# A change to a kernel

A Trainium2 kernel in raw Bass. Each change is traced through the code before it is run; then its result is given, and at the end why.

## The inputs

From the reference program:

~~~python
D_MODEL = 1024
BATCH = 1
SEQ = 128
DEPTH = 1
DEC_BATCH = 1
DEC_SEQ = 128
PAST_LEN = 128
GRID_W = 64
N_HEADS_A = 8
HEAD_DIM_A = 64
D_A = N_HEADS_A * HEAD_DIM_A
WIN_ROWS = 8
WIN_COLS = 16
Q_COL_BLOCK = 16
K_COL_BLOCK = 2 * WIN_COLS
CTX_Q_BLOCK = 128
D_CONV = 512
CONV_WIDTH = 31
N_HEADS_M = 4
HEAD_DIM_M = 128
D_M = N_HEADS_M * HEAD_DIM_M
N_GATE_M = 4 * N_HEADS_M
CHUNK = 64
N_EXPERTS = 32
TOP_K = 4
D_EXPERT = 1024
SWIGLU_ALPHA = 1.702
SWIGLU_LIMIT = 7.0
MOE_BLOCK = 128
N_IN = 3 * D_A + 2 * D_CONV + 4 * D_M + N_GATE_M + 3 * D_MODEL
GATE_OFF = 3 * D_A + 2 * D_CONV + 4 * D_M
RMS_EPS = 1e-6
LN_EPS = 1e-5
kernel_name = 'hybrid_natten_conformer_mlstm_moe_step'
~~~

The reference program's inputs, by name, type and shape:

~~~text
x_prompt: float32 [1, 128, 1024]
x_sample: float32 [1, 128, 1024]
cache_k: float32 [1, 1, 128, 8, 64]
cache_v: float32 [1, 1, 128, 8, 64]
state_C: float32 [1, 1, 2, 4, 128, 128]
state_n: float32 [1, 1, 2, 4, 128]
state_m: float32 [1, 1, 2, 4]
c: float32 [1, 1024]
c_ctx: float32 [1024]
norm1_g: float32 [1, 1024]
w_mod: float32 [1, 1024, 6144]
b_mod: float32 [1, 6144]
w_in: float32 [1, 1024, 7696]
b_in: float32 [1, 7696]
rpb: float32 [1, 8, 15, 31]
w_dw: float32 [1, 31, 512]
b_dw: float32 [1, 512]
cln_g: float32 [1, 512]
cln_b: float32 [1, 512]
mnorm_g: float32 [1, 512]
w_pa: float32 [1, 512, 1024]
w_pc: float32 [1, 512, 1024]
w_pm: float32 [1, 512, 1024]
w_out: float32 [1, 1024, 1024]
norm2_g: float32 [1, 1024]
w_router: float32 [1, 1024, 32]
b_router: float32 [1, 32]
w_gu: float32 [1, 32, 1024, 2048]
b_gu: float32 [1, 32, 2048]
w_down: float32 [1, 32, 1024, 1024]
b_down: float32 [1, 32, 1024]
final_g: float32 [1024]
~~~

## The kernel

This version passes the check below. Parts that the changes do not touch are left out, as marked.

~~~python
from contextlib import ExitStack
import numpy as np
import concourse.bass as bass
from concourse import mybir
F32 = mybir.dt.float32
I32 = mybir.dt.int32
U32 = mybir.dt.uint32
ALU = mybir.AluOpType
ACT = mybir.ActivationFunctionType
AX = mybir.AxisListType.X
P = 128
D = 1024
KD = D // P
L = 128
TOK = 2 * L
GRID_W = 64
NH, HD = 8, 64
MH = 4
WIN_ROWS, WIN_COLS = 8, 16
RPB_ROWS, RPB_COLS = 2 * WIN_ROWS - 1, 2 * WIN_COLS - 1
CONV_W = 31
PAD = CONV_W // 2
NE, TOPK = 32, 4
SLOTS = 64
MAX_PASS = NE + TOK * TOPK // SLOTS
# ... lines 26 to 31 left out
CHUNK = 4096
RING = 6
# ... lines 34 to 62 left out
T_ALL = T_BEFORE + NE
N_TAB = T_ALL + 1
ACT_BLOCKS = 6
def hybrid_layer(nc, trunk_w, w_gu, w_down, x_t, params, w_gate, b_gate, m_init, k_ctx_t, v_ctx,
                 c_init_t, rpb, w_router, b_router, b_gu, b_down,
                 y_t, k_new_t, v_new_t, c_new, n_new, m_new):
    with ExitStack() as ctx:
# ... lines 70 to 73 left out
        ring = sb("ring", [P, RING, CHUNK])
# ... lines 75 to 79 left out
        rstd = sb("rstd", [P, TOK])
        ident = sb("ident", [P, P])
        ones = sb("ones", [P, P])
        strict = sb("strict", [P, P])
        iota = sb("iota", [P, TOK + 1])
# ... lines 85 to 88 left out
        wgate = sb("wgate", [P, KD, 16])
        bgate = sb("bgate", [MH, 4])
        minit = sb("minit", [MH, 2])
        kctx = sb("kctx", [P, 4, L])
        vctx = sb("vctx", [P, NH * HD])
        cinit = sb("cinit", [P, 2, MH, P + 1])
        abias = sb("abias", [P, NH, L])
# ... lines 96 to 104 left out
        bank = [ctx.enter_context(nc.psum_tensor(f"bank{i}", [P, 512], F32)) for i in range(8)]
        def carve(base, at, shape, parts=P):
# ... lines 107 to 113 left out
        def carve_all(base, what):
            out, at = {}, 0
# ... lines 116 to 134 left out
        mod_rows = [work[:, at:at + 512] for at in (2048, 1536, 2048)]
# ... lines 136 to 138 left out
        c_out = abias[:, :, :].rearrange("p (h e) k -> p h e k", h=MH)
        sm = carve_all(small, [("amax", [NH, 2]), ("aneg", [NH, 2]), ("asum", [NH, 2]), ("arec", [NH, 2]),
                               ("cols", [10, MH]), ("em", [4, MH]), ("wsrc", [MH, 2]), ("den", [4]),
                               ("hsum", [8]), ("hvar", [8]), ("mlast", [2], MH)])
        sig_gate = zblocks("ka", 8)
        mo = carve_all(zf, [("h_tok", [2, D]), ("gath", [512]), ("xg", [4, 2, SLOTS]), ("glu", [512]), ("lin", [512]),
                            ("sig", [512]), ("act", [512]), ("actt", [4, 2, SLOTS]), ("y", [512]),
                            ("selt", [2, 2, L]), ("sel", [2, SLOTS]), ("selz", [2, 3 * SLOTS]), ("esel", [SLOTS], NE)])
        bgu = mf[0:NE, :]
        bdn = abias[0:NE, :, :].rearrange("p a b -> p (a b)")
        rt = carve_all(work, [("lg", [2, NE]), ("top", [2, 8]), ("idxf", [2, 8]), ("ex", [2, TOPK]),
                              ("neg", [2]), ("sum", [2]), ("oh", [2 * TOPK, NE]),
                              ("ohg", [2 * TOPK, NE]), ("picked", [2, NE]), ("posm", [2, NE + 1]),
                              ("gm", [2, NE + 1]), ("cmp", [3], NE), ("np", [1], NE), ("pinc", [1], NE),
                              ("past", [MAX_PASS + 1], NE), ("tabf", [N_TAB], 1), ("brt", [NE], 1), ("brs", [2, NE], 1), ("lt", [TOK]),
                              ("wrs", [2 * KD, NE])])
        wrt = cinit[:, :, :, :].rearrange("p a b c -> p (a b c)")[:, 0:KD * NE].rearrange(
            "p (k e) -> p k e", k=KD)
        idx = sb("idx", [P, 2, 8], U32)
        def pcol(name, i=0, n=1):
            return par[:, PC[name] + i:PC[name] + i + n]
        def per_stream(v):
            return v.rearrange("p k (s t) -> p (k s) t", s=2)
        def over(v, n):
            return v.unsqueeze(2).to_broadcast([v.shape[0], v.shape[1], n])
        chunk_in = [sem(f"chunk_in{i}") for i in range(RING)]
        S = {}
        def S_(names):
            for n in names.split():
                S[n] = sem(n)
        S_("chunk_used x_in par_in gatew_in mrow_in kctx_in vctx_in cinit_in rpb_in bgu_in router_in bdn_in")
        S_("ones_made consts_made pads_made squared ssq var root cond_sig cond_ready mod_summed mod_kept mod_turned "
           "mod_made h_ready bias_turned bias_ready")
        S_("block_made proj_kept gates_summed gates_kept cg_sig glu_done f_abs f_exp f_log rows_ready w_ready "
           "km_scaled cols_turned cols_kept em_ready conv_step conv_sum conv_sq conv_sqsum conv_var conv_root "
           "conv_lin conv_sig yc_ready va_turned va_kept v_turned v_kept")
        S_("scored exp_in exp_done probs_ready probs_turned pt_kept attended att_kept")
        S_("spread decayed keyed ptm_ready summed inter_made inter_kept kw_ready state_made state_kept ns_made "
           "hm_var hm_root hm_ready hm_turned om_sig ym_ready")
        S_("gate_made merge_made gate_sig merge_read mixed h2_turned h2_kept out_made wrs_ready shift_summed brs_ready zeroed raw_logits lt_ready h2_scaled h2_first h2_last logits_made top_made top_exp picked_made gm_made "
# ... lines 179 to 185 stand in the diff
                n[0] += 1
                ins.then_inc(S[name], 1)
                eng.wait_ge(S[name], n[0])
            return link
        def arrived(eng, c):
            eng.wait_ge(chunk_in[c % RING], 16 * (c // RING + 1))
        def expert_slot(j):
            return (N_TRUNK + j) % RING
        def expert_arrived(eng, j, e):
            before = len([c for c in range(N_TRUNK) if c % RING == expert_slot(j)])
# ... lines 196 to 201 stand in the diff
            if u % 4 == 3:
                eng.wait_ge(S["chunk_used"], C_MERGE + 3 * (u // 8) + (u % 8) // 4 + 1)
            else:
                eng.wait_ge(S["gate_made"], 3 * (u // 4) + u % 4 + 1)
# ... lines 206 to 210 left out
        def table(eng, at, lo, hi):
            return eng.value_load(tab[0:1, bass.ds(at, 1)], min_val=lo, max_val=hi)
        block = ctx.enter_context(nc.Block())
        @block.sync
# ... lines 215 to 222 stand in the diff
                    sp.wait_ge(S["chunk_used"], r * RING + (s + 1 - RING))
                    sp.dma_start(ring[:, s, :], trunk_w[bass.ds(r * RING + s, 1)].rearrange(
                        "o p n -> (o p) n")).then_inc(chunk_in[s], 16)
            for c in range(rounds * RING, N_TRUNK):
                sp.wait_ge(S["chunk_used"], c - RING + 1)
                sp.dma_start(ring[:, c % RING, :], trunk_w[c]).then_inc(chunk_in[c % RING], 16)
            def expert_chunk(e, j):
# ... lines 230 to 233 left out
                return w[bass.ds(e, 1), bass.ds(j * n * P, n * P), :].rearrange("o (k p) n -> p (o k) n", p=P)
            def slot(j):
                n = KD // GU_CHUNKS if j < GU_CHUNKS else KD // DN_CHUNKS
                return ring[:, expert_slot(j), :].rearrange("p (k n) -> p k n", k=n)
            for j in range(RING):
                sp.wait_ge(S["chunk_used"], N_TRUNK - RING + j + 1)
                sp.dma_start(slot(j), expert_chunk(0, j)).then_inc(chunk_in[expert_slot(j)], 16)
            sp.wait_ge(S["table_made"], 1)
            with sp.Fori(1, NE) as e:
                before = table(sp, e + T_BEFORE, 1, MAX_PASS)
                for j in range(RING):
                    sp.wait_ge(S["chunk_used"], before * RING + (N_TRUNK - RING + j + 1))
                    sp.dma_start(slot(j), expert_chunk(e, j)).then_inc(chunk_in[expert_slot(j)], 16)
        @block.gpsimd
        def _(pool):
            link = linker(pool, "pool_step")
            link(pool.memset(ident[:, :], 0.0))
            link(pool.affine_select(out=ident[:, :], in_=ident[:, :], compare_op=ALU.not_equal, fill=1.0,
# ... lines 252 to 257 left out
            for r in range(2):
                link(pool.affine_select(out=mirror[:, :], in_=mirror[:, :], compare_op=ALU.not_equal, fill=1.0,
                                        base=-(2 * r * GRID_W + GRID_W - 1), pattern=[[1, P]], channel_multiplier=1))
            link(pool.memset(strict[:, :], 1.0))
            link(pool.affine_select(out=strict[:, :], in_=strict[:, :], compare_op=ALU.is_gt, fill=0.0,
# ... lines 263 to 271 left out
            half = WIN_COLS // 2
            for r in range(2):
                m = amask[r * GRID_W:(r + 1) * GRID_W, :].rearrange("p (r c) -> p r c", r=2)
                low, high = m[:, :, 0:GRID_W - WIN_COLS], m[:, :, WIN_COLS:GRID_W]
                link(pool.affine_select(out=low, in_=low, compare_op=ALU.is_ge, fill=FAR, base=half,
                                        pattern=[[0, 2], [1, GRID_W - WIN_COLS]], channel_multiplier=-1))
                link(pool.affine_select(out=high, in_=high, compare_op=ALU.is_ge, fill=FAR,
                                        base=half - 1 - WIN_COLS,
                                        pattern=[[0, 2], [-1, GRID_W - WIN_COLS]], channel_multiplier=1))
            pool.iota(iota[:, :], pattern=[[1, TOK + 1]], base=0, channel_multiplier=0,
                      allow_small_or_imprecise_dtypes=True).then_inc(S["consts_made"], 1)
        @block.scalar
        def _(act):
# ... lines 285 to 302 stand in the diff
            def square(t):
                func(h[:, 2 * t:2 * t + 2, :], x[:, 2 * t:2 * t + 2, :], ACT.Square).then_inc(S["squared"], 1)
            act.wait_ge(S["x_in"], 16)
# ... lines 306 to 309 left out
            cond_in = pcol("cond", 0, 2 * KD).rearrange("p (k s) -> p k s", k=KD)
            func(cond[:, :, 0:2], cond_in, ACT.Sigmoid).then_inc(S["cond_sig"], 1)
            norm_root(1)
            def keep_mod(g):
# ... lines 314 to 316 left out
                func(mod_rows[g], mod_bank[g][:, :], ACT.Copy).then_inc(S["mod_kept"], 1)
            keep_mod(0)
            def keep_proj(i):
                act.wait_ge(S["chunk_used"], C_PROJ[i] + 1)
                for b in range(4):
                    func(z[:, 4 * i + b, :], bank[2 * (i % 2) + b // 2][:, (b % 2) * TOK:(b % 2 + 1) * TOK],
                         ACT.Identity, bias=pcol("b_in", 4 * i + b)).then_inc(S["proj_kept"], 1)
# ... lines 324 to 328 left out
            act.wait_ge(S["mrow_in"], 32)
            for q in range(4):
                func(gates[:, q, :], bank[6][32 * q:32 * q + MH, 0:TOK], ACT.Identity,
                     bias=bgate[:, q:q + 1]).then_inc(S["gates_kept"], 1)
# ... lines 333 to 337 left out
            for d in range(2):
                func(rows["w"][:, d, :], negm[:, d, L:TOK], ACT.Exp, bias=minit[:, d:d + 1]
# ... lines 340 to 346 left out
            act.dma_start(k_new_t, z[:, Z["ka"]:Z["ka"] + 4, 0:L]).then_inc(S["kv_stored"], 16)
            act.dma_start(v_new_t, z[:, Z["va"]:Z["va"] + 4, 0:L]).then_inc(S["kv_stored"], 16)
            act.wait_ge(S["va_turned"], 1)
            act.wait_ge(S["glu_done"], 1)
            for s in range(2):
                func(va_tok[:, s, :], bank[6 + s][:, :], ACT.Copy).then_inc(S["va_kept"], 1)
# ... lines 353 to 359 left out
            def exponentials(i):
# ... lines 361 to 364 left out
                func(att["p"][:, i % 2, 0:L], b[:, 0:L], ACT.Exp, scale=ATT_SCALE, bias=sm["aneg"][:, i, 0:1],
                     accum_out=sm["asum"][:, i, 0:1]).then_inc(S["exp_done"], 1)
                func(att["p"][:, i % 2, L:3 * L], b[:, L:3 * L], ACT.Exp, scale=ATT_SCALE,
                     bias=sm["aneg"][:, i, 1:2], accum_out=sm["asum"][:, i, 1:2]).then_inc(S["exp_done"], 1)
# ... lines 369 to 375 left out
            func(zblocks("km"), zblocks("km"), ACT.Copy, scale=M_SCALE).then_inc(S["km_scaled"], 1)
# ... lines 377 to 387 left out
            act.wait_ge(S["kv_stored"], 32)
            act.wait_ge(S["attended"], NH)
# ... lines 390 to 398 left out
            func(sm["em"], sm["cols"][:, 4:8, :], ACT.Exp, scale=-1.0).then_inc(S["em_ready"], 1)
            act.wait_ge(S["conv_var"], 1)
            func(rstd[:, :], rstd[:, :], ACT.Sqrt).then_inc(S["conv_root"], 1)
            merge_gate(2)
            act.wait_ge(S["att_kept"], NH // 2)
            act.wait_ge(S["mod_turned"], 3)
            for i in range(MH):
# ... lines 406 to 408 left out
                for q in range(4):
                    func(ml["decay"][:, q, :], bank[4][:, q * L:(q + 1) * L], ACT.Exp,
                         bias=sm["cols"][:, q, i:i + 1]).then_inc(S["decayed"], 1)
# ... lines 412 to 414 left out
                for d in range(2):
                    func(ml["inter"][:, d, 1, :], bank[0][:, d * (P + 1):(d + 1) * (P + 1)], ACT.Copy,
                         scale=sm["cols"][:, 8 + d, i:i + 1]).then_inc(S["inter_kept"], 1)
# ... lines 418 to 423 left out
                func(c_out[:, i, :, :], bank[3][:, 0:2 * P].rearrange("p (a b) -> p a b", a=2), ACT.Copy
                     ).then_inc(S["state_kept"], 1)
                func(n_out[:, i * P:(i + 1) * P], bank[3][0:2, TOK:TOK + P], ACT.Copy).then_inc(S["state_kept"], 1)
# ... lines 427 to 429 left out
            act.dma_start(c_new, c_out).then_inc(S["state_stored"], 16)
            act.dma_start(n_new, n_out).then_inc(S["state_stored"], 16)
            act.dma_start(m_new, sm["mlast"]).then_inc(S["state_stored"], 16)
# ... lines 433 to 435 left out
            func(sm["hvar"], sm["hvar"], ACT.Sqrt).then_inc(S["hm_root"], 1)
# ... lines 437 to 440 left out
            act.wait_ge(S["state_stored"], 48)
            act.dma_start(bdn, b_down).then_inc(S["bdn_in"], 16)
            act.wait_ge(S["hm_ready"], 1)
            func(sm["hvar"], sm["hvar"], ACT.Sqrt)
# ... lines 445 to 447 left out
            act.dma_start(bgu, b_gu).then_inc(S["bgu_in"], 16)
            norm_root(2)
            func(sm["em"], sm["em"], ACT.Exp, scale=-1.0)
            for k in range(ACT_BLOCKS):
                act.wait_ge(S["h2_scaled"], k // 4 + 1)
                for s in range(2):
                    hs = h[:, k, s * L:(s + 1) * L]
# ... lines 455 to 463 stand in the diff
                func(rt["ex"][:, s, :], rt["top"][:, s, 0:TOPK], ACT.Exp, bias=rt["neg"][:, s:s + 1],
                     accum_out=rt["sum"][:, s:s + 1]).then_inc(S["top_exp"], 1)
            def keep(out, in_, name):
                func(out, in_, ACT.Copy).then_inc(S[name], 1)
            def by_half(b):
                return bank[b][:, :].rearrange("p (j h c) -> p j h c", j=4, h=2)
# ... lines 470 to 502 stand in the diff
        def _(dve):
            link = linker(dve, "dve_step")
            def rstd_from(src, count, eps, ready, root, n):
                dve.tensor_scalar(rstd[:, :], src, 1.0 / count, eps, ALU.mult, ALU.add).then_inc(S[ready], 1)
                dve.wait_ge(S[root], n)
                link(dve.reciprocal(rstd[:, :], rstd[:, :]))
            def mod_group(g):
                dve.wait_ge(S["mod_turned"], g + 1)
                made = turn_bank[g][:, :].rearrange("p (j q c) -> p j q c", j=4, q=4)[:, :, :, 0:2]
                to = mod[:, 16 * g:16 * g + 16, :].rearrange("p (q j) s -> p j q s", q=4)
                bias = pcol("b_mod", 16 * g, 16).rearrange("p (q j) -> p j q", q=4)
                for j in range(4):
                    ins = dve.tensor_tensor(to[:, j, :, :], made[:, j, :, :], over(bias[:, j, :], 2), ALU.add)
                    ins.then_inc(S["mod_made"], 1)
                dve.wait_ge(S["mod_made"], 4 * g + 4)
                if g != 1:
                    i = g // 2
                    link(dve.scalar_tensor_tensor(gain[:, i, :, :], mod[:, 24 * i + 8:24 * i + 16, :], 1.0,
                                                  over(pcol(("norm1", "norm2")[i], 0, KD), 2), ALU.add, ALU.mult))
            def first_norm():
                dve.wait_ge(S["ssq"], 1)
                rstd_from(bank[4][:, 0:TOK], D, RMS_EPS, "var", "root", 1)
                link(dve.tensor_tensor(h[:, :, :], x[:, :, :],
                                       rstd[:, :].unsqueeze(1).to_broadcast([P, KD, TOK]), ALU.mult))
# ... lines 527 to 530 left out
            def modulate(which, k, s):
                hs = h[:, k, s * L:(s + 1) * L]
                return dve.tensor_scalar(hs, hs, gain[:, which, k, s:s + 1], mod[:, 24 * which + k, s:s + 1],
                                         ALU.mult, ALU.add)
            dve.memset(ones[:, :], 1.0).then_inc(S["ones_made"], 1)
# ... lines 536 to 539 left out
            dve.tensor_tensor(cond[:, :, 0:2], cond[:, :, 0:2],
                              pcol("cond", 0, 2 * KD).rearrange("p (k s) -> p k s", k=KD), ALU.mult
# ... lines 542 to 544 left out
            for q in range(2):
                dve.scalar_tensor_tensor(abias[:, 4 * q:4 * q + 4, :],
                                         bank[6 + q][:, :].rearrange("p (a b) -> p a b", a=4), 1.0 / ATT_SCALE,
                                         amask[:, :].unsqueeze(1).to_broadcast([P, 4, L]), ALU.mult, ALU.add
# ... lines 549 to 581 left out
            for b in range(4):
                dve.tensor_scalar(accs[b], conv_in(b, 0), pcol("w_dw", b * CONV_W), pcol("b_dw", b),
                                  ALU.mult, ALU.add).then_inc(S["conv_step"], 1)
# ... lines 585 to 628 left out
            for b in range(4):
                dve.tensor_scalar(acc[:, b, :], acc[:, b, :], pcol("cln_g", b), pcol("cln_b", b),
                                  ALU.mult, ALU.add).then_inc(S["conv_lin"] if b == 3 else S["conv_step"], 1)
            mod_group(1)
            mod_group(2)
            def merge(u):
# ... lines 635 to 640 left out
                else:
                    link(dve.tensor_tensor(sg, sg, pr, ALU.mult))
                    dve.tensor_tensor(merged[:, b, :], merged[:, b, :], sg, ALU.add).then_inc(S["merge_read"], 1)
# ... lines 644 to 693 left out
            link(dve.tensor_reduce(sm["hvar"], sq, AX, ALU.add))
            dve.tensor_scalar(sm["hvar"], sm["hvar"], 1.0 / P, LN_EPS, ALU.mult, ALU.add).then_inc(S["hm_var"], 1)
            dve.wait_ge(S["hm_root"], 1)
            link(dve.reciprocal(sm["hvar"], sm["hvar"]))
            dve.tensor_tensor(hv, hv, over(sm["hvar"], P), ALU.mult).then_inc(S["hm_ready"], 1)
            dve.wait_ge(S["hm_turned"], 1)
            dve.wait_ge(S["om_sig"], 1)
            for i in range(MH):
                om = branch_out["m"][:, i, :]
                ins = dve.scalar_tensor_tensor(om, bank[4 + i // 2][:, (i % 2) * TOK:(i % 2 + 1) * TOK],
                                               pcol("mnorm", i), om, ALU.mult, ALU.mult)
# ... lines 705 to 708 left out
            for s in range(2):
                dve.tensor_tensor(rt["wrs"][:, s * KD:(s + 1) * KD, :], wrt, over(gain[:, 1, :, s], NE), ALU.mult
                                  ).then_inc(S["wrs_ready"], 1)
            dve.wait_ge(S["shift_summed"], 1)
            dve.tensor_tensor(rt["brs"], bank[6][0:1, 0:2 * NE].rearrange("p (s e) -> p s e", s=2),
                              rt["brt"].unsqueeze(1).to_broadcast([1, 2, NE]), ALU.add).then_inc(S["brs_ready"], 1)
            dve.memset(rt["gm"], 0.0)
            dve.memset(rt["posm"], 0.0)
            link(dve.memset(mo["selz"], 0.0))
            dve.memset(mo["selt"], 0.0).then_inc(S["selt_kept"], 1)
            dve.memset(mo["y"], 0.0).then_inc(S["y_kept"], 1)
            def add_gated(part, t):
                for k in range(2 * t, 2 * t + 2):
                    for s in range(2):
                        at = (k % 2) * TOK + s * L
                        ins = dve.scalar_tensor_tensor(x[:, k, s * L:(s + 1) * L], bank[4 + t][:, at:at + L],
                                                       mod[:, part + k, s:s + 1], x[:, k, s * L:(s + 1) * L],
                                                       ALU.mult, ALU.add)
# ... lines 727 to 734 left out
            rstd_from(bank[4][:, 0:TOK], D, RMS_EPS, "var", "root", 2)
            dve.wait_ge(S["raw_logits"], 1)
            dve.tensor_tensor(rt["lt"], bank[5][:, 0:TOK], rstd[:, :], ALU.mult).then_inc(S["lt_ready"], 1)
            dve.wait_ge(S["mixed"], 4)
            for half in range(2):
                dve.tensor_tensor(h[:, 4 * half:4 * half + 4, :], x[:, 4 * half:4 * half + 4, :],
# ... lines 741 to 747 stand in the diff
            for s in range(2):
                ins = dve.max_index(idx[:, s, :], rt["top"][:, s, :], rt["lg"][:, s, :])
            link(ins)
            link(dve.tensor_copy(rt["idxf"], idx[:, :, :]))
            for s in range(2):
                ins = dve.tensor_tensor(rt["oh"][:, TOPK * s:TOPK * s + TOPK, :],
                                        iota[:, 0:NE].unsqueeze(1).to_broadcast([P, TOPK, NE]),
                                        over(rt["idxf"][:, s, 0:TOPK], NE), ALU.is_equal)
            link(ins)
            for s in range(2):
                dve.tensor_reduce(rt["picked"][:, s, :], rt["oh"][:, TOPK * s:TOPK * s + TOPK, :].rearrange(
                    "p k e -> p e k"), AX, ALU.add).then_inc(S["picked_made"], 1)
# ... lines 760 to 763 left out
                for s in range(2):
                    ins = modulate(1, k, s)
                ins.then_inc(S["h2_last"], 1)
# ... lines 767 to 773 stand in the diff
                    dve.tensor_scalar(mo["sel"][:, s, :], iota[:, bass.ds(base + 1, SLOTS)],
                                      rt["posm"][:, s, bass.ds(e, 1)], None, ALU.is_equal
                                      ).then_inc(S["sel_ready"], 1)
                dve.tensor_copy(mo["esel"], ident[0:NE, bass.ds(e, 1)].to_broadcast([NE, SLOTS])
# ... lines 778 to 788 stand in the diff
            link(dve.reciprocal(rt["sum"], rt["sum"]))
            for s in range(2):
                ins = dve.tensor_scalar(rt["ex"][:, s, :], rt["ex"][:, s, :], rt["sum"][:, s:s + 1], None, ALU.mult)
            link(ins)
            for s in range(2):
                ins = dve.tensor_tensor(rt["ohg"][:, TOPK * s:TOPK * s + TOPK, :],
                                        rt["oh"][:, TOPK * s:TOPK * s + TOPK, :], over(rt["ex"][:, s, :], NE), ALU.mult)
            link(ins)
            for s in range(2):
                ins = dve.tensor_reduce(rt["gm"][:, s, 0:NE], rt["ohg"][:, TOPK * s:TOPK * s + TOPK, :].rearrange(
                    "p k e -> p e k"), AX, ALU.add)
# ... lines 800 to 806 stand in the diff
            dve.tensor_copy(tab[:, :], rt["tabf"]).then_inc(S["table_made"], 1)
            def gate_selected(n, e):
                dve.wait_ge(S["sel_ready"], n * 2 + 2)
                for s in range(2):
                    dve.tensor_scalar(mo["selz"][:, s, SLOTS:2 * SLOTS], mo["sel"][:, s, :],
                                      rt["gm"][:, s, bass.ds(e, 1)], None, ALU.mult).then_inc(S["selg_ready"], 1)
            dve.wait_ge(S["gm_made"], 1)
            gate_selected(0, 0)
            dve.wait_ge(S["table_made"], 1)
            n_pass = table(dve, T_ALL, NE, MAX_PASS)
            STEPS = 2
            with dve.Fori(0, n_pass) as n:
                dve.wait_ge(S["gathered"], n + 1)
# ... lines 820 to 822 left out
                select(e_next, table(dve, n + 1 + T_BASE, 0, TOK - SLOTS))
                dve.wait_ge(S["chunk_used"], n * RING + (N_TRUNK + GU_CHUNKS))
                dve.tensor_scalar(mo["glu"], bank[5][:, :], LIMIT, None, ALU.min).then_inc(S["glu_ready"], 1)
                dve.tensor_scalar(mo["lin"], bank[6][:, :], LIMIT, -LIMIT, ALU.min, ALU.max
                                  ).then_inc(S["dve_pass"], 1)
                dve.wait_ge(S["sig_ready"], n + 1)
                dve.tensor_tensor(mo["sig"], mo["sig"], mo["glu"], ALU.mult).then_inc(S["dve_pass"], 1)
                dve.wait_ge(S["dve_pass"], n * STEPS + STEPS)
                dve.scalar_tensor_tensor(mo["act"], mo["lin"], 1.0, mo["sig"], ALU.add, ALU.mult
# ... lines 832 to 847 stand in the diff
                for k in range(KD):
                    if k % 2 == 0:
                        pe.wait_ge(S["squared"], 4 * (n - 1) + k // 2 + 1)
                    ins = pe.matmul(to, ones[:, :], h[:, k, :], start=k == 0, stop=k == KD - 1)
                ins.then_inc(S["ssq"], 1)
            def trunk_chunk(c, k):
                return ring[:, c % RING, :].rearrange("p (k n) -> p k n", k=k)
            def product(c, b, src, to, h_blocks=False):
                w = trunk_chunk(c, KD)
                for k in range(KD):
                    if h_blocks:
                        pe.wait_ge(S["h_ready"], 2 * k + 2)
                    ins = pe.matmul(to, w[:, k, b * P:(b + 1) * P], src[:, k, :], start=k == 0, stop=k == KD - 1)
                return ins
            def product4(c, src, to):
                arrived(pe, c)
                for b in range(4):
                    ins = product(c, b, src, to(b))
# ... lines 866 to 880 left out
            def mod_turn(g):
                pe.wait_ge(S["mod_kept"], g + 1)
                for j in range(4):
                    ins = pe.transpose(turn_bank[g][:, j * P:(j + 1) * P], mod_rows[g][:, j * P:(j + 1) * P], ident[:, :])
# ... lines 885 to 904 left out
            pe.wait_ge(S["rpb_in"], 64)
# ... lines 906 to 910 left out
            pe.wait_ge(S["gatew_in"], 16)
# ... lines 912 to 952 left out
            def attend(i):
# ... lines 954 to 957 left out
                to = bank[(i // 2) % 2][o:o + HD, :]
# ... lines 959 to 964 left out
            pe.wait_ge(S["kctx_in"], 16)
            pe.wait_ge(S["vctx_in"], 16)
# ... lines 967 to 977 left out
            pe.wait_ge(S["exp_done"], 2 * NH)
            pe.wait_ge(S["pt_kept"], NH)
            pe.wait_ge(S["att_kept"], NH // 2)
# ... lines 981 to 1068 left out
            pe.wait_ge(S["cinit_in"], 16)
# ... lines 1070 to 1091 left out
            for i in range(MH):
                for s in range(2):
                    at = (i % 2) * TOK + s * L
                    ins = pe.transpose(bank[4 + i // 2][:, at:at + L], hm[:, s, i, :], ident[:, :])
# ... lines 1096 to 1123 left out
                    q = k % 4
                    ins = pe.matmul(bank[5][NE * q:NE * (q + 1), s * L:(s + 1) * L], rt["wrs"][:, s * KD + k, :],
                                    x[:, k, s * L:(s + 1) * L], start=k < 4, stop=k >= 4)
            ins.then_inc(S["raw_logits"], 1)
# ... lines 1128 to 1164 stand in the diff
                    for f in range(2):
                        ins = pe.matmul(bank[4][f * SLOTS:(f + 1) * SLOTS, :], mo["sel"][:, s, :],
                                        mo["h_tok"][:, s, f * 512:(f + 1) * 512], start=s == 0, stop=s == 1)
                ins.then_inc(S["gathered"], 1)
            def turn4(to, src, name):
# ... lines 1170 to 1207 stand in the diff
                    for i in range(2):
                        k = 2 * j + i
                        for u in range(2):
                            for f in range(2):
                                at = u * D + f * 512
                                ins = pe.matmul(bank[5 + u][f * SLOTS:(f + 1) * SLOTS, :],
# ... lines 1214 to 1238 stand in the diff
                    expert_arrived(pe, GU_CHUNKS + j, e)
                    w = trunk_chunk(expert_slot(GU_CHUNKS + j), 4)
                    for i in range(4):
                        for f in range(2):
                            ins = pe.matmul(bank[7][f * SLOTS:(f + 1) * SLOTS, :], mo["actt"][:, i, j, :],
                                            w[:, i, f * 512:(f + 1) * 512], start=False, stop=j + i == 4)
# ... lines 1245 to 1253 stand in the diff
                if k % 2:
                    ins.then_inc(S["acc_turned"], 1)
            norm_sum(3, bank[0][:, 0:TOK])
# ... lines 1257 to 1261 left out
def pack(a):
    dA, dC, dM = NH * HD, 4 * P, MH * P
    sizes = [("qa", dA), ("ka", dA), ("va", dA), ("cu", dC), ("cg", dC), ("qm", dM), ("km", dM), ("vm", dM),
             ("om", dM), ("gate", 16), ("ga", D), ("gc", D), ("gm", D)]
    w_in, b_in = a["w_in"][0], a["b_in"][0]
    w, b, at = {}, {}, 0
    for name, n in sizes:
        w[name], b[name] = w_in[:, at:at + n], b_in[at:at + n]
        at += n
# ... lines 1271 to 1277 left out
    for br in BRANCHES:
        trunk += [_chunks(w["g" + br]), _chunks(a["w_p" + br][0], D)]
    trunk.append(_chunks(a["w_out"][0]))
    params = {
        "norm1": _blocks(a["norm1_g"][0]), "norm2": _blocks(a["norm2_g"][0]), "final": _blocks(a["final_g"]),
        "b_mod": _blocks(a["b_mod"][0]),
        "b_in": np.concatenate([_blocks(b[n]) for n in PROJ + ["g" + br for br in BRANCHES]], axis=1),
# ... lines 1285 to 1287 left out
        "cond": np.stack([_blocks(a["c_ctx"]), _blocks(a["c"][0])], axis=2).reshape(P, -1),
    }
    x_all = np.concatenate([a["x_prompt"][0], a["x_sample"][0]], axis=0)
    c_init = np.concatenate([a["state_C"][0, 0].transpose(3, 0, 1, 2), a["state_n"][0, 0].transpose(2, 0, 1)[..., None]],
                            axis=3)
    packed = {
        "trunk_w": np.concatenate(trunk, axis=0),
# ... lines 1295 to 1297 left out
        "params": np.concatenate([params[n] for n, _ in PAR_WIDTHS], axis=1),
# ... lines 1299 to 1332 left out
~~~

## The check

Each version is built for the chip and then run in the instruction-level simulator with its race detector on. The run must end, and the outputs must be finite and agree with the reference within bounds. A version can fail by a data race, a semaphore race, a deadlock, NaN or inf, wrong values, a read of memory that it has not written, or a refusal by the build. The simulator fills memory that was never written with NaN and refuses most reads of bytes that still belong to an earlier tile.

## Change 1, to the kernel above

~~~diff
--- before.py
+++ after.py
@@ -179,7 +179,7 @@
            "ranked counted np_made before_made past_made tab_summed table_made ")
         S_("sel_ready esel_ready selg_ready biased gathered gath_kept xg_turned xg_ready glu_ready sig_ready act_ready "
            "act_turned actt_kept selt_turned selt_kept y_kept scattered acc_kept acc_turned y_ready")
-        S_("dve_step act_step pool_step dve_pass kv_stored state_stored y_stored")
+        S_("acc_copied dve_step act_step pool_step dve_pass kv_stored state_stored y_stored")
         def linker(eng, name):
             n = [0]
             def link(ins):
@@ -196,6 +196,8 @@
             eng.wait_ge(chunk_in[expert_slot(j)], e * 16 + 16 * (before + 1))
         def late_bank(t):
             return bank[2 + t % 2][:, 0:TOK]
+        def turn_h_bank(half, s):
+            return bank[4 + (2 * half + s) % 3]
         def unit_bank(u):
             return bank[1 + u % 2][:, 0:TOK]
         def gate_summed(eng, u):
@@ -215,8 +217,21 @@
         def _(sp):
             sp.dma_start(x[:, :, :], x_t).then_inc(S["x_in"], 16)
             sp.dma_start(par[:, :], params).then_inc(S["par_in"], 16)
-            for c in range(RING):
+            for c in range(RING - 1):
                 sp.dma_start(ring[:, c, :], trunk_w[c]).then_inc(chunk_in[c], 16)
+            sp.dma_start(wgate[:, :, :], w_gate).then_inc(S["gatew_in"], 16)
+            sp.dma_start(bgate[:, :], b_gate).then_inc(S["mrow_in"], 16)
+            sp.dma_start(minit[:, :], m_init).then_inc(S["mrow_in"], 16)
+            for r in range(2):
+                for rk in range(2):
+                    at = (rk - r + WIN_ROWS - 1) * RPB_COLS + WIN_COLS - 1 - (GRID_W - 1)
+                    sp.dma_start(abias[r * GRID_W:(r + 1) * GRID_W, :, rk * GRID_W:(rk + 1) * GRID_W],
+                                  bass.AP(rpb.tensor, at, [[1, GRID_W], [RPB_ROWS * RPB_COLS, NH], [1, GRID_W]])
+                                  ).then_inc(S["rpb_in"], 16)
+            sp.dma_start(kctx[:, :, :], k_ctx_t).then_inc(S["kctx_in"], 16)
+            sp.dma_start(vctx[:, :], v_ctx).then_inc(S["vctx_in"], 16)
+            sp.dma_start(cinit[:, :, :, :], c_init_t).then_inc(S["cinit_in"], 16)
+            sp.dma_start(ring[:, RING - 1, :], trunk_w[RING - 1]).then_inc(chunk_in[RING - 1], 16)
             rounds = N_TRUNK // RING
             with sp.Fori(1, rounds) as r:
                 for s in range(RING):
@@ -285,18 +300,6 @@
             link = linker(act, "act_step")
             def func(out, in_, f, **kw):
                 return act.activation(out, in_, f, **kw)
-            act.dma_start(wgate[:, :, :], w_gate).then_inc(S["gatew_in"], 16)
-            act.dma_start(bgate[:, :], b_gate).then_inc(S["mrow_in"], 16)
-            act.dma_start(minit[:, :], m_init).then_inc(S["mrow_in"], 16)
-            for r in range(2):
-                for rk in range(2):
-                    at = (rk - r + WIN_ROWS - 1) * RPB_COLS + WIN_COLS - 1 - (GRID_W - 1)
-                    act.dma_start(abias[r * GRID_W:(r + 1) * GRID_W, :, rk * GRID_W:(rk + 1) * GRID_W],
-                                  bass.AP(rpb.tensor, at, [[1, GRID_W], [RPB_ROWS * RPB_COLS, NH], [1, GRID_W]])
-                                  ).then_inc(S["rpb_in"], 16)
-            act.dma_start(kctx[:, :, :], k_ctx_t).then_inc(S["kctx_in"], 16)
-            act.dma_start(vctx[:, :], v_ctx).then_inc(S["vctx_in"], 16)
-            act.dma_start(cinit[:, :, :, :], c_init_t).then_inc(S["cinit_in"], 16)
             def norm_root(n):
                 act.wait_ge(S["var"], n)
                 func(rstd[:, :], rstd[:, :], ACT.Sqrt).then_inc(S["root"], 1)
@@ -455,9 +458,9 @@
                     ins = func(hs, hs, ACT.Identity, scale=gain[:, 1, k, s:s + 1], bias=mod[:, 24 + k, s:s + 1])
                 ins.then_inc(S["h2_first"], 1)
             for half in range(2):
-                act.wait_ge(S["h2_turned"], half + 1)
                 for s in range(2):
-                    func(mo["h_tok"][:, s, half * 512:(half + 1) * 512], bank[4 * half + s][:, :], ACT.Copy
+                    act.wait_ge(S["h2_turned"], 2 * half + s + 1)
+                    func(mo["h_tok"][:, s, half * 512:(half + 1) * 512], turn_h_bank(half, s)[:, :], ACT.Copy
                          ).then_inc(S["h2_kept"], 1)
             act.wait_ge(S["top_made"], 1)
             for s in range(2):
@@ -470,33 +473,34 @@
             act.wait_ge(S["gathered"], 1)
             keep(mo["gath"], bank[4][:, :], "gath_kept")
             act.wait_ge(S["xg_turned"], 1)
-            keep(mo["xg"], by_half(6), "xg_ready")
+            keep(mo["xg"], by_half(4), "xg_ready")
             act.wait_ge(S["table_made"], 1)
             n_pass = table(act, T_ALL, NE, MAX_PASS)
             with act.Fori(0, n_pass) as n:
+                act.wait_ge(S["gathered"], n + 2)
+                keep(mo["gath"], bank[4][:, :], "gath_kept")
                 act.wait_ge(S["glu_ready"], n + 1)
                 func(mo["sig"], mo["glu"], ACT.Sigmoid, scale=ALPHA).then_inc(S["sig_ready"], 1)
-                act.wait_ge(S["gathered"], n + 2)
-                keep(mo["gath"], bank[4][:, :], "gath_kept")
+                act.wait_ge(S["xg_turned"], n + 2)
+                keep(mo["xg"], by_half(4), "xg_ready")
                 act.wait_ge(S["act_turned"], n + 1)
                 keep(mo["actt"], by_half(5), "actt_kept")
-                act.wait_ge(S["xg_turned"], n + 2)
-                keep(mo["xg"], by_half(6), "xg_ready")
                 act.wait_ge(S["selt_turned"], n + 1)
-                keep(mo["selt"], bank[4][:, :].rearrange("p (s h t) -> p s h t", s=2, h=2), "selt_kept")
+                keep(mo["selt"], bank[6][:, :].rearrange("p (s h t) -> p s h t", s=2, h=2), "selt_kept")
                 act.wait_ge(S["chunk_used"], n * RING + (N_TRUNK + RING))
                 keep(mo["y"], bank[7][:, :], "y_kept")
-            act.wait_ge(S["scattered"], n_pass + 1)
-            for q in range(4):
-                func(mo["h_tok"][:, q // 2, (q % 2) * 512:(q % 2 + 1) * 512], bank[q][:, :], ACT.Copy
-                     ).then_inc(S["acc_kept"], 1)
+            func(sm["hvar"], sm["hvar"], ACT.Sqrt)
+            for f in range(2):
+                act.wait_ge(S["scattered"], 2 * f + 1)
+                func(mo["h_tok"][:, 0, f * 512:(f + 1) * 512], bank[f][:, :], ACT.Copy).then_inc(S["acc_kept"], 1)
             for t in range(4):
                 act.wait_ge(S["mixed"], 4 + t + 1)
                 square(t)
             norm_root(3)
-            act.wait_ge(S["y_ready"], 1)
-            act.dma_start(y_t, x[:, :, :]).then_inc(S["y_stored"], 16)
-            act.wait_ge(S["y_stored"], 16)
+            for t in range(4):
+                act.wait_ge(S["y_ready"], 2 * t + 2)
+                act.dma_start(y_t[:, 2 * t:2 * t + 2, :], x[:, 2 * t:2 * t + 2, :]).then_inc(S["y_stored"], 16)
+            act.wait_ge(S["y_stored"], 64)
             act.wait_ge(S["kv_stored"], 32)
             act.wait_ge(S["state_stored"], 48)
         @block.vector
@@ -741,7 +745,7 @@
                                   rstd[:, :].unsqueeze(1).to_broadcast([P, 4, TOK]), ALU.mult
                                   ).then_inc(S["h2_scaled"], 1)
             dve.wait_ge(S["logits_made"], 1)
-            link(dve.tensor_copy(rt["lg"], bank[6][:, 0:2 * NE].rearrange("p (a b) -> p a b", a=2)))
+            link(dve.tensor_copy(rt["lg"], bank[7][:, 0:2 * NE].rearrange("p (a b) -> p a b", a=2)))
             for s in range(2):
                 ins = dve.max(rt["top"][:, s, :], rt["lg"][:, s, :])
             link(ins)
@@ -767,7 +771,7 @@
             dve.wait_ge(S["ranked"], 1)
             dve.wait_ge(S["picked_made"], 2)
             link(dve.scalar_tensor_tensor(rt["posm"][:, :, 0:NE],
-                                          bank[6][:, 64:64 + 2 * NE].rearrange("p (a b) -> p a b", a=2), 1.0,
+                                          bank[7][:, 64:64 + 2 * NE].rearrange("p (a b) -> p a b", a=2), 1.0,
                                           rt["picked"], ALU.add, ALU.mult))
             def select(e, base):
                 for s in range(2):
@@ -778,11 +782,11 @@
                                 ).then_inc(S["esel_ready"], 1)
             select(0, 0)
             dve.wait_ge(S["counted"], 1)
-            link(dve.tensor_scalar(rt["cmp"], iota[0:NE, SLOTS:TOK:SLOTS], bank[7][0:NE, 0:1], None, ALU.is_lt))
+            link(dve.tensor_scalar(rt["cmp"], iota[0:NE, SLOTS:TOK:SLOTS], bank[7][0:NE, 128:129], None, ALU.is_lt))
             link(dve.tensor_reduce(rt["np"], rt["cmp"], AX, ALU.add))
             dve.tensor_scalar(rt["np"], rt["np"], 1.0, None, ALU.add).then_inc(S["np_made"], 1)
             dve.wait_ge(S["before_made"], 1)
-            link(dve.tensor_tensor(rt["pinc"], bank[7][0:NE, 1:2], rt["np"], ALU.add))
+            link(dve.tensor_tensor(rt["pinc"], bank[7][0:NE, 129:130], rt["np"], ALU.add))
             dve.tensor_scalar(rt["past"], iota[0:NE, 0:MAX_PASS + 1], rt["pinc"], None, ALU.is_ge
                               ).then_inc(S["past_made"], 1)
             dve.wait_ge(S["top_exp"], 2)
@@ -800,7 +804,7 @@
             ins.then_inc(S["gm_made"], 1)
             dve.wait_ge(S["tab_summed"], 1)
             M1 = MAX_PASS + 1
-            link(dve.tensor_copy(rt["tabf"], bank[7][0:1, 64:64 + N_TAB]))
+            link(dve.tensor_copy(rt["tabf"], bank[7][0:1, 192:192 + N_TAB]))
             base = rt["tabf"][:, T_BASE:T_BASE + M1]
             link(dve.tensor_tensor(base, iota[0:1, 0:M1], base, ALU.subtract))
             link(dve.tensor_scalar(base, base, float(SLOTS), float(TOK - SLOTS), ALU.mult, ALU.min))
@@ -832,16 +836,19 @@
                                          ).then_inc(S["act_ready"], 1)
                 dve.wait_ge(S["selt_turned"], n + 1)
                 gate_selected(n + 1, e_next)
+            for f in range(2):
+                dve.wait_ge(S["scattered"], 2 * f + 2)
+                dve.tensor_copy(mo["h_tok"][:, 1, f * 512:(f + 1) * 512], bank[2 + f][:, :]
+                                ).then_inc(S["acc_copied"], 1)
             for t in range(4):
                 dve.wait_ge(S["acc_turned"], t + 1)
                 add_gated(40, t)
             dve.wait_ge(S["mixed"], 8)
             dve.wait_ge(S["ssq"], 3)
             rstd_from(bank[0][:, 0:TOK], D, RMS_EPS, "var", "root", 3)
-            link(dve.tensor_tensor(x[:, :, :], x[:, :, :], rstd[:, :].unsqueeze(1).to_broadcast([P, KD, TOK]),
-                                   ALU.mult))
-            dve.tensor_tensor(x[:, :, :], x[:, :, :], over(pcol("final", 0, KD), TOK), ALU.mult
-                              ).then_inc(S["y_ready"], 1)
+            for k in range(KD):
+                dve.scalar_tensor_tensor(x[:, k, :], x[:, k, :], pcol("final", k), rstd[:, :], ALU.mult, ALU.mult
+                                         ).then_inc(S["y_ready"], 1)
         @block.tensor
         def _(pe):
             def norm_sum(n, to):
@@ -1128,37 +1135,36 @@
             def clear(q):
                 return pe.matmul(bank[q][:, :], selrow[0:1, 1, :], x[0:1, 0:2, :].rearrange("p a b -> p (a b)"),
                                  start=True, stop=False, skip_group_check=True)
-            clear(2)
-            clear(3)
+            for q in range(4):
+                clear(q)
             pe.wait_ge(S["lt_ready"], 1)
             for s in range(2):
-                to = bank[6][:, s * NE:(s + 1) * NE]
+                to = bank[7][:, s * NE:(s + 1) * NE]
                 pe.matmul(to, rt["lt"][:, s * L:(s + 1) * L], stack[:, :], start=True, stop=False)
                 ins = pe.matmul(to, ones[0:1, :], rt["brs"][:, s, :], start=False, stop=True)
             ins.then_inc(S["logits_made"], 1)
-            def turn_h(half):
+            def turn_h(half, s):
                 for k in range(4 * half, 4 * half + 4):
                     if k < ACT_BLOCKS:
                         pe.wait_ge(S["h2_first"], k + 1)
                     else:
                         pe.wait_ge(S["h2_last"], k - ACT_BLOCKS + 1)
-                    for s in range(2):
-                        ins = pe.transpose(bank[4 * half + s][:, (k % 4) * P:(k % 4 + 1) * P],
-                                           h[:, k, s * L:(s + 1) * L], ident[:, :])
+                    ins = pe.transpose(turn_h_bank(half, s)[:, (k % 4) * P:(k % 4 + 1) * P],
+                                       h[:, k, s * L:(s + 1) * L], ident[:, :])
                 ins.then_inc(S["h2_turned"], 1)
-            turn_h(0)
+            turn_h(0, 0)
+            turn_h(0, 1)
             pe.wait_ge(S["picked_made"], 2)
-            pe.matmul(bank[6][:, 64:64 + NE], strict[:, :], rt["picked"][:, 0, :], start=True, stop=True)
-            pe.matmul(bank[6][:, 64 + NE:64 + 2 * NE], ones[:, :], rt["picked"][:, 0, :], start=True, stop=False)
-            pe.matmul(bank[6][:, 64 + NE:64 + 2 * NE], strict[:, :], rt["picked"][:, 1, :], start=False, stop=True
+            pe.matmul(bank[7][:, 64:64 + NE], strict[:, :], rt["picked"][:, 0, :], start=True, stop=True)
+            pe.matmul(bank[7][:, 64 + NE:64 + 2 * NE], ones[:, :], rt["picked"][:, 0, :], start=True, stop=False)
+            pe.matmul(bank[7][:, 64 + NE:64 + 2 * NE], strict[:, :], rt["picked"][:, 1, :], start=False, stop=True
                       ).then_inc(S["ranked"], 1)
             for s in range(2):
-                ins = pe.matmul(bank[7][0:NE, 0:1], rt["picked"][:, s, :], ones[:, 0:1], start=s == 0, stop=s == 1)
+                ins = pe.matmul(bank[7][0:NE, 128:129], rt["picked"][:, s, :], ones[:, 0:1], start=s == 0, stop=s == 1)
             ins.then_inc(S["counted"], 1)
-            turn_h(1)
-            pe.wait_ge(S["h2_kept"], 2)
-            clear(0)
-            clear(1)
+            turn_h(1, 0)
+            pe.wait_ge(S["h2_kept"], 1)
+            turn_h(1, 1)
             def gather(n):
                 pe.wait_ge(S["sel_ready"], n * 2 + 2)
                 for s in range(2):
@@ -1170,38 +1176,37 @@
                 for j in range(4):
                     ins = pe.transpose(bank[to][:, j * P:(j + 1) * P], src[:, j * P:(j + 1) * P], ident[:, :])
                 ins.then_inc(S[name], 1)
-            def scatter():
-                for q in range(4):
-                    ins = pe.matmul(bank[q][:, :], mo["selt"][:, q // 2, q % 2, :], mo["y"], start=False, stop=False,
-                                    skip_group_check=True)
-                ins.then_inc(S["scattered"], 1)
+            def scatter(q):
+                return pe.matmul(bank[q][:, :], mo["selt"][:, q // 2, q % 2, :], mo["y"], start=False, stop=False,
+                                 skip_group_check=True)
             pe.wait_ge(S["np_made"], 1)
-            pe.matmul(bank[7][0:NE, 1:2], strict[0:NE, 0:NE], rt["np"], start=True, stop=True
+            pe.matmul(bank[7][0:NE, 129:130], strict[0:NE, 0:NE], rt["np"], start=True, stop=True
                       ).then_inc(S["before_made"], 1)
             pe.wait_ge(S["h2_kept"], 4)
             gather(0)
             pe.wait_ge(S["past_made"], 1)
             M1 = MAX_PASS + 1
-            row = bank[7][0:1, 64:64 + N_TAB]
+            row = bank[7][0:1, 192:192 + N_TAB]
             pe.matmul(row[:, T_EXP:T_EXP + M1], ones[0:NE, 0:1], rt["past"], start=True, stop=True)
             pe.matmul(row[:, T_BASE:T_BASE + M1], rt["np"], rt["past"], start=True, stop=True)
             pe.matmul(row[:, T_BEFORE:T_BEFORE + NE], rt["np"], strict[0:NE, 0:NE], start=True, stop=True)
             pe.matmul(row[:, T_ALL:T_ALL + 1], rt["np"], ones[0:NE, 0:1], start=True, stop=True
                       ).then_inc(S["tab_summed"], 1)
             pe.wait_ge(S["gath_kept"], 1)
-            turn4(6, mo["gath"], "xg_turned")
+            turn4(4, mo["gath"], "xg_turned")
             pe.wait_ge(S["bgu_in"], 16)
             pe.wait_ge(S["bdn_in"], 16)
             pe.wait_ge(S["table_made"], 1)
             n_pass = table(pe, T_ALL, NE, MAX_PASS)
             with pe.Fori(0, n_pass) as n:
                 e = table(pe, n + T_EXP, 0, NE - 1)
-                pe.wait_ge(S["xg_ready"], n + 1)
                 pe.wait_ge(S["esel_ready"], n + 1)
+                pe.wait_ge(S["selt_kept"], n + 1)
                 for f in range(2):
                     for u in range(2):
-                        ins = pe.matmul(bank[5 + u][f * SLOTS:(f + 1) * SLOTS, :], mo["esel"],
-                                        bgu[:, u * D + f * 512:u * D + (f + 1) * 512], start=True, stop=False)
+                        pe.matmul(bank[5 + u][f * SLOTS:(f + 1) * SLOTS, :], mo["esel"],
+                                  bgu[:, u * D + f * 512:u * D + (f + 1) * 512], start=True, stop=False)
+                pe.wait_ge(S["xg_ready"], n + 1)
                 for j in range(GU_CHUNKS):
                     expert_arrived(pe, j, e)
                     w = trunk_chunk(expert_slot(j), 2)
@@ -1214,25 +1219,29 @@
                                                 mo["xg"][:, k % 4, k // 4, :], w[:, i, at:at + 512],
                                                 start=False, stop=k == KD - 1)
                     ins.then_inc(S["chunk_used"], 1)
-                    if j == 1:
+                    if j == 0:
                         pe.wait_ge(S["y_kept"], n + 1)
                         for f in range(2):
                             ins = pe.matmul(bank[7][f * SLOTS:(f + 1) * SLOTS, :], mo["esel"],
                                             bdn[:, f * 512:(f + 1) * 512], start=True, stop=False)
                         ins.then_inc(S["biased"], 1)
-                pe.wait_ge(S["selt_kept"], n + 1)
-                scatter()
-                gather(n + 1)
+                        scatter(0)
+                    if j == 1:
+                        scatter(1)
+                        scatter(2)
+                    if j == 2:
+                        gather(n + 1)
+                scatter(3)
+                pe.wait_ge(S["gath_kept"], n + 2)
+                turn4(4, mo["gath"], "xg_turned")
                 pe.wait_ge(S["act_ready"], n + 1)
                 turn4(5, mo["act"], "act_turned")
-                pe.wait_ge(S["gath_kept"], n + 2)
-                turn4(6, mo["gath"], "xg_turned")
                 pe.wait_ge(S["selg_ready"], n * 2 + 2)
                 for s in range(2):
                     for f in range(2):
                         at = (1 - f) * SLOTS
                         q = 2 * s + f
-                        ins = pe.transpose(bank[4][:, q * P:(q + 1) * P], mo["selz"][:, s, at:at + P], ident[:, :])
+                        ins = pe.transpose(bank[6][:, q * P:(q + 1) * P], mo["selz"][:, s, at:at + P], ident[:, :])
                 ins.then_inc(S["selt_turned"], 1)
                 pe.wait_ge(S["actt_kept"], n + 1)
                 for j in range(DN_CHUNKS):
@@ -1245,9 +1254,12 @@
                     ins.then_inc(S["chunk_used"], 1)
             pe.wait_ge(S["y_kept"], n_pass + 1)
             pe.wait_ge(S["selt_kept"], n_pass + 1)
-            scatter()
-            pe.wait_ge(S["acc_kept"], 4)
+            for q in (0, 2, 1, 3):
+                scatter(q).then_inc(S["scattered"], 1)
             for k in range(KD):
+                if k % 4 == 0:
+                    pe.wait_ge(S["acc_kept"], k // 4 + 1)
+                    pe.wait_ge(S["acc_copied"], k // 4 + 1)
                 for s in range(2):
                     at = (k % 2) * TOK + s * L
                     ins = pe.transpose(bank[4 + k // 2][:, at:at + L], mo["h_tok"][:, s, k * P:(k + 1) * P], ident[:, :])
~~~

### Trace

1. Hunks in order.
- New semaphore `acc_copied`; `turn_h_bank(half, s)` = `bank[4 + (2*half+s) % 3]`.
- Loads of `wgate`, `bgate`, `minit`, `abias`, `kctx`, `vctx`, `cinit` move from ACT to SP; ring slot 5 is issued after them.
- ACT: `h_tok` copies wait `h2_turned` 1..4; `xg` comes from bank 4, `selt` from bank 6; loop reordered; extra Sqrt on `hvar`; two tail copies (banks 0, 1); `y_t` stored in four DMAs.
- DVE: logits, ranks, counts, table read from bank 7 (columns 0, 64, 128, 129, 192); tail copies of banks 2, 3; final scale per `k`.
- PE: four `clear`s up front; routing matmuls to bank 7; `turn_h` per stream; `scatter(0)` to `scatter(2)` and `gather(n+1)` inside the gate/up chunks, `scatter(3)` after them; `xg` turn to bank 4, `selt` turn to bank 6; tail scatters increment `scattered`.

2. Moved loads. Semaphores and totals are kept: `mrow_in` 32, `rpb_in` 4×16 = 64, the rest 16 each. The printed readers wait for the full totals. SP and ACT are both HWDGE issuers and no cast is involved. Each ring slot still gets one DMA in round 0, so `arrived` counts hold.

3. `turn_h` banks. (0,0)→4, (0,1)→5, (1,0)→6, (1,1)→4. The reuse of bank 4 follows `pe.wait_ge(S["h2_kept"], 1)`, which is ACT's copy of (0,0). Bank 5 held the raw logits, read by DVE before `lt_ready`, and PE waits for `lt_ready` first. Bank 6 is read by the `brs_ready` instruction, earlier on DVE than `lt_ready`. `gather(0)` into bank 4 follows `h2_kept` 4. The early `clear(0)`, `clear(1)` depend on waits for the earlier readers of those banks, and those lines are left out.

4. Bank 7, PE writes against DVE reads. In order of PE issue:
- Logits, columns 0:64, then `logits_made`. DVE copies with `link`, later `picked_made`.
- After `pe.wait_ge(S["picked_made"], 2)`: three rank matmuls to columns 64:128, the last incrementing `ranked`.
- Directly after, with no wait: two matmuls to `bank[7][0:NE, 128:129]`, incrementing `counted`.

DVE does `dve.wait_ge(S["ranked"], 1)`, then `picked_made` 2, then reads `bank[7][:, 64:64 + 2 * NE]` for `posm` on all 128 partitions.

5. Is the `posm` read ordered against the count matmuls? The read is released by `ranked`; `dve.wait_ge(S["counted"], 1)` comes only after `select(0, 0)`. On PE nothing between `ranked` and the count matmuls waits for DVE. So a PE write to bank 7, partitions 0–31 (quadrant 0), is unordered with a DVE read of bank 7 covering quadrant 0. Columns 128 and 64:128 are disjoint, but the Trainium skill, "PSUM — Partial Sum Buffer", states that two engines on one bank × quadrant collide even at disjoint columns. Before the change the ranks were in bank 6 and the count in bank 7, so the pair is new. No line closes it.

6. The rest of bank 7. The `129:130` matmul waits `np_made`, which DVE increments after the linked `posm` and `cmp` reads. The table row, 192:192+`N_TAB`, waits `past_made`, after the linked `pinc` read. `MAX_PASS` = 32 + 256·4/64 = 48, M1 = 49. `T_EXP`, `T_BASE`, `T_BEFORE` are left out; two rows of 49 plus 32 plus 1 would give 131 and end at 323, under 512. The bias matmul in trip 0 follows `table_made`, after the linked `tabf` copy. These are all ordered.

7. Loop, bank 4. Prologue: `gather(0)`, ACT copy (`gath_kept` 1), PE `turn4(4)` after that wait, ACT copy (`xg_ready` 1). Trip n: `gather(n+1)` at j=2 follows `xg_ready` n+1, so ACT has left the bank. `turn4(4)` follows `gath_kept` n+2. ACT's `xg` overwrite waits `xg_turned` n+2, and the transposes follow all gate/up matmuls; the Trainium skill, "TensorE: Matmul & The Clock Gate", states that matmuls complete in program order. `gath` overwrite waits `gathered` n+2, issued after the previous turn. Trip 0 uses values 1, 2, 2; trip 20 uses 21, 22, 22.

8. Banks 5, 6. The bias writes at trip start now wait `selt_kept` n+1. The memset gives 1, trip n−1's copy gives n+1, so bank 6 is free. Bank 5's `actt` copy of trip n−1 was awaited by `actt_kept` n in the previous trip. In trip 0, `h2_kept` 4 covers both banks. The `selt` transposes into bank 6 follow `act_ready` n+1, whose instruction follows `dve_pass` 2n+2, which includes the `lin` read of bank 6.

9. `y` and `selt`. With ring 6, `KD`=8 and k = 2j+i, there are four gate/up chunks and two down chunks. Scatters 0..3 follow `y_kept` n+1 and `selt_kept` n+1. ACT overwrites `selt` after `selt_turned` n+1 and `y` after `chunk_used` reaches the trip's end; both increments come after `scatter(3)` on PE. The bank 7 bias follows `y_kept` n+1. `esel` is rewritten by `select(e_next)` behind waits in lines 820–822, which are left out; `biased` still exists and now fires earlier.

10. Deadlock? `gather(n+1)` needs `sel_ready` 2n+4 from DVE trip n, which needs `gathered` n+1 and presumably `biased`, both issued before j=2. ACT trip n: `gathered` n+2, then `glu_ready`, which needs the four chunks, not blocked by ACT. PE's `act_ready` wait needs `sig_ready`, which ACT gives before waiting on `xg_turned`. `act_turned`, `selt_turned`, `actt_kept` follow in a consistent order. No cycle appears in the printed lines.

11. Tail. Order (0, 2, 1, 3) gives `scattered` 1 = bank 0, 2 = bank 2, 3 = bank 1, 4 = bank 3. ACT waits 1 and 3 for banks 0, 1; DVE waits 2 and 4 for banks 2, 3. Each reader has its own bank, after that bank's write. No increments occur in the loop, so counts start at 0. PE at k=0 waits both copies at 1 (columns 0:512), at k=4 both at 2. The transposes into bank 7 follow `y_kept` n_pass+1. `h_tok` was last read by the final gather, earlier on PE.

12. Final scale and stores. Each `scalar_tensor_tensor` writes its own `x[:, k, :]`, after the linked reciprocal; `mixed` 8 and `ssq` 3 cover prior writers and the squares. `y_ready` 2t+2 covers k = 2t, 2t+1. `y_stored` is awaited only at the full 64.

13. Extra Sqrt on `hvar`. Its ACT predecessor on those bytes lies far back, behind many semaphore round trips through ACT's later increments; the input is a square root already, so it stays finite. `hvar` is not read afterwards in the printed lines.

14. Weighing. One unordered pair remains: the `posm` read of bank 7 against the count matmuls in the same bank and quadrant, unordered on every schedule and met before the expert loop. The bytes are disjoint, so a detector that compares only addresses would let it through; the check counts bank conflicts, so the forecast is a data race. Unseen waits around the early clears are a lesser risk of the same kind.

Verdict before the run: it fails with a data race (chance of passing: 33 in 100).

### Result

The version failed with a data race.

~~~text
PsumBankConflict: PSUM bank conflict (core 0): DVE READ(bank7) and the earlier PE WRITE(bank7) both use PSUM bank 7, partitions 0-31, and nothing orders them: the earlier instruction is PE instruction #1017 and engine DVE is only synchronized with PE instructions through #1015.
Prior Instruction I-2722 :  PE Matmult out=[dt.float32@bank7_set+128:[[512, 32], [1, 1]]] in=[dt.float32@ones_set:[[128, 128], [1, 1]], dt.float32@work_set+652:[[2840, 128], [1, 32]]] start_tensor_calc=False stop_tensor_calc=True tile_size=(128, 32) tile_position=(0, 0)  update:S[counted]++1
Current Instruction I-1298 : DVE TensorScalarPtr wait:S[picked_made]>=2 out=[dt.float32@work_set+684:[[2840, 128], [33, 2], [1, 32]]] in=[dt.float32@bank7_set+64:[[512, 128], [1, 64]], 1, dt.float32@work_set+620:[[2840, 128], [1, 64]]] op0=AluOpType.add reverse0=False op1=AluOpType.mult reverse1=False apply_transpose=False is_tensor_scalar_addr=False is_scalar_tensor_tensor=True is_tensor_tensor_scan=False negate_second_output=False  update:S[dve_step]++1
~~~

## Trying a fix

Step 5 found this: DVE's `posm` read of bank 7 is synchronized only through PE #1015, while count matmul #1017 writes partitions 0-31 of the same bank. The read needs a wait on `counted`; PE issues both matmuls without needing DVE's read.

~~~diff
--- before.py
+++ after.py
@@ -770,4 +770,5 @@
                 ins.then_inc(S["h2_last"], 1)
             dve.wait_ge(S["ranked"], 1)
+            dve.wait_ge(S["counted"], 1)
             dve.wait_ge(S["picked_made"], 2)
             link(dve.scalar_tensor_tensor(rt["posm"][:, :, 0:NE],
~~~

The added wait puts both count matmuls before the `posm` read. The next bank 7 write waits for `np_made`, which follows that read. No cycle arises: the count matmuls need only `picked_made` 2, already issued by DVE, and they precede `turn_h(1, 0)`. The later `counted` wait becomes redundant. What remains is a hidden fault, most likely around the early `clear(0)` and `clear(1)` or the left-out loop waits; passing is the likelier outcome. Chance of passing: 85 in 100.

The patched version passed the check.

The run confirms that with the added `counted` wait the patched version passes; it was not run on a chip. The patch cures the fault: the wait orders every PE write of this group before the `posm` read. It gives up only an overlap that the bank rule forbids, and nothing else of the change. The `ranked` wait and the later `counted` wait are now redundant. No hunk of the change was tested alone.

## Why change 1 failed

The rule: two engines must not use one bank and 32-partition quadrant unordered, even at disjoint columns. It comes from the Trainium skill, "PSUM — Partial Sum Buffer", and the run agrees. In the original kernel separate banks protected the pair: the ranks were in bank 6 and the count in bank 7.

A chip would be harmed when the two accesses overlap: by that page a collision raises `PSUM_COLLISION` and the reader mostly gets wrong data (not run on a chip).

The trace in hindsight. Step 5 decided it, on the order set out in step 4. The doubt in step 14 about a detector comparing only addresses is settled: disjoint columns were reported. Step 3 (early `clear(0)`, `clear(1)`), step 9 (the `esel` waits) and step 10 ("presumably `biased`") rested on left-out lines; step 6 assumed the table offsets, and 48, 49, 131 and 323 recount. The patched version keeps all of those lines and passed, so the simulator does not object to them. The trace named no second fault, and none appeared.

To carry over. When results are packed into one PSUM bank at different columns, check every pair of accesses by two different engines, reads and writes alike, to that bank and a shared quadrant: one must be ordered before the other. A semaphore incremented by the write of the columns being read does not order a later write to the same bank. Either that write must be complete before the read starts, or it must itself wait for the read.
